# A change to a kernel

A Trainium2 kernel in Tile for eight cores. Each change is traced through the code before it is run; then its result is given, and at the end why.

## The inputs

From the reference program:

~~~python
D_MODEL = 2048
BATCH = 1
SEQ = 256
DEPTH = 1
EPS = 1e-6
SSM_D_INNER = 2 * D_MODEL
SSM_HEAD_DIM = 64
SSM_N_HEADS = SSM_D_INNER // SSM_HEAD_DIM
SSM_N_GROUPS = 8
SSM_HEADS_PER_GROUP = SSM_N_HEADS // SSM_N_GROUPS
SSM_D_STATE = 128
SSM_CONV = 4
SSM_CHUNK = 128
SSM_CONV_DIM = SSM_D_INNER + 2 * SSM_N_GROUPS * SSM_D_STATE
SSM_PROJ = SSM_D_INNER + SSM_CONV_DIM + SSM_N_HEADS
GDN_N_HEADS = 16
GDN_HEAD_K = 128
GDN_HEAD_V = 256
GDN_KEY_DIM = GDN_N_HEADS * GDN_HEAD_K
GDN_VAL_DIM = GDN_N_HEADS * GDN_HEAD_V
GDN_CONV = 4
GDN_CHUNK = 64
GDN_CONV_DIM = 2 * GDN_KEY_DIM + GDN_VAL_DIM
GDN_PROJ = GDN_CONV_DIM + GDN_VAL_DIM + 2 * GDN_N_HEADS
N_BRANCHES = 2
GATE_PROJ = N_BRANCHES * D_MODEL
IN_PROJ = SSM_PROJ + GDN_PROJ + GATE_PROJ
PEER_HEADS = 8
PEER_N_KEYS = 128
PEER_N_EXPERTS = PEER_N_KEYS * PEER_N_KEYS
PEER_D_KEY = 256
PEER_HALF = PEER_D_KEY // 2
PEER_TOPK = 16
PEER_TOKEN_BLOCK = 128
kernel_name = "hybrid_ssd_gdn_peer_block"
~~~

The reference program's inputs, by name, type and shape, before any split over the cores:

~~~text
x: bfloat16 [1, 256, 2048]
mix_norm_w: bfloat16 [1, 2048]
w_in: bfloat16 [1, 2048, 26720]
gate_b: bfloat16 [1, 2, 2048]
ssm_conv_w: bfloat16 [1, 4, 6144]
ssm_conv_b: bfloat16 [1, 6144]
ssm_dt_bias: bfloat16 [1, 64]
ssm_a_log: bfloat16 [1, 64]
ssm_d: bfloat16 [1, 64]
ssm_norm_w: bfloat16 [1, 4096]
gdn_conv_w: bfloat16 [1, 4, 8192]
gdn_dt_bias: bfloat16 [1, 16]
gdn_a_log: bfloat16 [1, 16]
gdn_norm_w: bfloat16 [1, 256]
w_branch_ssm: bfloat16 [1, 4096, 2048]
w_branch_gdn: bfloat16 [1, 4096, 2048]
w_out: bfloat16 [1, 2048, 2048]
ffn_norm_w: bfloat16 [1, 2048]
peer_w_q: bfloat16 [1, 2048, 2048]
peer_sub_keys: bfloat16 [1, 8, 2, 128, 128]
peer_u: bfloat16 [1, 16384, 2048]
peer_v: bfloat16 [1, 16384, 2048]
final_norm_w: bfloat16 [2048]
~~~

## The kernel

This version passes the check below. Parts that the changes do not touch are left out, as marked.

~~~python
from concourse import mybir
import concourse.bass as bass
from concourse.masks import make_identity
from concourse.kernels.custom_comms.mesh import (
    tile_mesh_allgather_device,
    tile_mesh_alltoall_device,
)
ACT = mybir.ActivationFunctionType
ALU = mybir.AluOpType
AX = mybir.AxisListType
F32 = mybir.dt.float32
BF16 = mybir.dt.bfloat16
I32 = mybir.dt.int32
U32 = mybir.dt.uint32
GRP = [list(range(8))]
EPS = 1e-6
GB = 10304
def input_shard_spec():
    c8 = ("core_a", "core_b", "hbm")
    return {
        "w_branch_ssm": (None, None, c8),
        "w_branch_gdn": (None, None, c8),
# ... lines 23 to 35 left out
DBG = None
def kernel(tc, ins, outs):
    nc = tc.nc
    V, S, G, T, SY = nc.vector, nc.scalar, nc.gpsimd, nc.tensor, nc.sync
# ... lines 40 to 42 left out
    def dump(name, ap, shape, dt=F32):
        if DBG is not None:
            d = nc.dram_tensor("dbg_" + name, list(shape), dt)
            G.dma_start(out=d[tuple(slice(None) for _ in shape)], in_=ap)
            DBG.append("dbg_" + name)
    from contextlib import ExitStack
    with ExitStack() as es:
        cst = es.enter_context(tc.tile_pool(name="cst", bufs=1))
        wp = es.enter_context(tc.tile_pool(name="wp", bufs=1))
        ur = es.enter_context(tc.tile_pool(name="ur", bufs=2))
        mid_es = ExitStack()
        mid = mid_es.enter_context(tc.tile_pool(name="mid", bufs=1))
        wk = mid_es.enter_context(tc.tile_pool(name="wk", bufs=2))
        ps = es.enter_context(tc.psum_pool(name="ps", bufs=3))
        ps2 = es.enter_context(tc.psum_pool(name="ps2", bufs=2))
        def rsqrt(x, shape):
            a = wk.tile(list(shape), F32, name="rq_a", tag="rqa", bufs=4)
            b = wk.tile(list(shape), F32, name="rq_b", tag="rqb", bufs=4)
            ai = a[:].bitcast(I32)
            V.tensor_scalar(ai, x.bitcast(I32), 1, None, ALU.logical_shift_right)
            V.tensor_scalar(ai, ai, -1.0, float(0x5F3759DF), ALU.mult, ALU.add)
            for it in range(2):
                V.scalar_tensor_tensor(b[:], a[:], -0.5, a[:], ALU.mult, ALU.mult)
                V.tensor_tensor(b[:], b[:], x, ALU.mult)
                V.scalar_tensor_tensor(x if it == 1 else a[:], b[:], 1.5, a[:], ALU.add, ALU.mult)
        def acc():
            return ps.tile([128, 512], F32, name="acc", tag="acc")
        def ch():
            return ps.tile([128, 512], F32, name="ch", tag="ch")
        def tpb(dt=BF16):
            return ps2.tile([128, 8, 128], dt, name="tpb", tag="tpb")
        def W16(name, slot):
            return wp.tile([128, 8192], BF16, name=name, tag=f"s{slot}")
# ... lines 76 to 79 left out
        for tt in range(2):
            SY.dma_start(out=xs[:, tt, :], in_=xv[:, tt, :])
        cw = ur.tile([4, 2048], BF16, name="cw", tag="u")
# ... lines 83 to 85 left out
        mwr = wk.tile([32, 128], BF16, name="mwr", bufs=1)
        S.dma_start(out=mwr[0:16, :], in_=ins["mix_norm_w"][0].rearrange("(a b) -> a b", a=16))
# ... lines 88 to 91 left out
        wsm = cst.tile([128, 16, 12], BF16, name="wsm")
        SY.dma_start(out=wsm[:, :, 0:8], in_=win[:, :, bass.ds(pid * 8 + 10240, 8)])
        SY.dma_start(out=wsm[:, :, 8:10], in_=win[:, :, bass.ds(pid * 2 + GB + 12304, 2)])
        SY.dma_start(out=wsm[:, :, 10:12], in_=win[:, :, bass.ds(pid * 2 + GB + 12288, 2)])
        sb12 = cst.tile([128, 12], BF16, name="sb12")
        V.memset(sb12[:], 0.0)
        al10 = cst.tile([128, 10], BF16, name="al10")
        SY.dma_start(out=sb12[:, 0:8], in_=ins["ssm_dt_bias"][0].partition_broadcast(128))
        SY.dma_start(out=sb12[:, 8:10], in_=ins["gdn_dt_bias"][0].partition_broadcast(128))
        SY.dma_start(out=al10[:, 0:8], in_=ins["ssm_a_log"][0].partition_broadcast(128))
        SY.dma_start(out=al10[:, 8:10], in_=ins["gdn_a_log"][0].partition_broadcast(128))
        def load_w(cols, t):
            n = sum(w for _, _, w in cols)
            tv = t[:, 0:16 * n].rearrange("p (ko n) -> p ko n", ko=16)
            o = 0
            for base, mul, w in cols:
                for kh in range(2):
                    SY.dma_start(out=tv[:, kh * 8:kh * 8 + 8, o:o + w],
                                 in_=win[:, kh * 8:kh * 8 + 8, bass.ds(pid * mul + base, w)])
                o += w
            return tv
        w_qk = load_w([(GB, 256, 256), (GB + 2048, 256, 256)], W16("w_qk", 0))
        brow = mid.tile([1, 768], BF16, name="brow")
        for (base, w, o) in ((0, 512, 0), (4096, 128, 512), (5120, 128, 640)):
            G.dma_start(out=brow[0:1, o:o + w], in_=scb[:, bass.ds(pid * w + base, w)])
        gnw = cst.tile([128, 256], BF16, name="gnw")
        SY.dma_start(out=gnw[:], in_=ins["gdn_norm_w"][0].partition_broadcast(128))
        itm = ur.tile([128, 1024], I32, name="itm", tag="u")
        iv = itm[:].rearrange("p (a b) -> p a b", a=8)
        skr = iv[:, 7, :].bitcast(BF16).rearrange("p (a b) -> p a b", a=2)
        SY.dma_start(out=skr, in_=ins["peer_sub_keys"][0, 0].rearrange("p k d -> k p d"))
        gbr = cw[0:2, 1792:2048]
        SY.dma_start(out=gbr, in_=ins["gate_b"][0])
# ... lines 125 to 128 left out
        dsk = cst.tile([128, 8], BF16, name="dsk")
        SY.dma_start(out=dsk[:], in_=ins["ssm_d"][0].partition_broadcast(128))
        snw = cst.tile([128, 512], BF16, name="snw")
        SY.dma_start(out=snw[:], in_=ins["ssm_norm_w"][0].partition_broadcast(128))
        w_zs = load_w([(0, 512, 512)], W16("w_zs", 4))
        w_zg = load_w([(GB + 8192, 512, 512)], W16("w_zg", 5))
        w_gt = load_w([(22624, 256, 256), (24672, 256, 256)], W16("w_gt", 6))
        ident = cst.tile([128, 128], BF16, name="ident")
        make_identity(nc, ident[:])
        onesf = cst.tile([128, 128], F32, name="onesf")
        V.memset(onesf[:], 1.0)
        onesb = cst.tile([1, 256], BF16, name="onesb")
        V.memset(onesb[:], 1.0)
        tri = cst.tile([128, 128], F32, name="tri")
        G.affine_select(tri[:], onesf[:], pattern=[[1, 128]], compare_op=ALU.is_ge, fill=0.0, base=0, channel_multiplier=-1)
        maskU = cst.tile([128, 128], BF16, name="maskU")
# ... lines 145 to 147 left out
        G.iota(ii, pattern=[[1, 128]], base=0, channel_multiplier=0)
        G.iota(jj, pattern=[[0, 128]], base=0, channel_multiplier=1)
        iob = cst.tile([128, 128], BF16, name="iob")
        V.tensor_copy(iob[:], ii)
        iof16 = cst.tile([128, 16], F32, name="iof16")
        V.tensor_copy(iof16[:], ii[:, 0:16])
        mixT = cst.tile([128, 16], F32, name="mixT")
        pt = tpb()
        T.transpose(pt[:, 0, 0:16], mwr[0:16, :], ident[0:16, 0:16])
        V.tensor_copy(mixT[:], pt[:, 0, 0:16])
        xnT = bct[:, 4096:8192].rearrange("p (a b) -> p a b", a=16)
        ss = cst.tile([128, 2], F32, name="ss")
        ss2 = cst.tile([128, 2, 2], F32, name="ss2")
        for tt in range(2):
# ... lines 162 to 179 left out
        negA = cst.tile([128, 10], F32, name="negA")
# ... lines 181 to 183 left out
        for tt in range(2):
            for ko in range(16):
                T.matmul(pss[:, tt * 12:tt * 12 + 12], xnT[:, ko, tt * 128:(tt + 1) * 128], wsm[:, ko, :], start=ko == 0, stop=ko == 15)
        sm = cst.tile([128, 2, 12], F32, name="sm")
        V.tensor_tensor(sm[:], pss[:, 0:24].rearrange("p (a b) -> p a b", a=2), sb12[:].unsqueeze(1).to_broadcast([128, 2, 12]), ALU.add)
        sp = cst.tile([128, 2, 10], F32, name="sp")
        S.activation(sp[:], sm[:, :, 0:10], ACT.Softplus)
        beta = cst.tile([128, 2, 2], F32, name="beta")
        S.activation(beta[:], sm[:, :, 10:12], ACT.Tanh, scale=0.5)
        V.tensor_scalar(beta[:], beta[:], 0.5, 0.5, ALU.mult, ALU.add)
        dta = cst.tile([128, 2, 10], F32, name="dta")
        V.tensor_tensor(dta[:], sp[:], negA[:].unsqueeze(1).to_broadcast([128, 2, 10]), ALU.mult)
        pcs = ch()
        for tt in range(2):
            T.matmul(pcs[:, tt * 20:tt * 20 + 10], tri[:], dta[:, tt, :], start=True, stop=True)
            T.matmul(pcs[:, tt * 20 + 10:tt * 20 + 20], onesf[:], dta[:, tt, :], start=True, stop=True)
        cs = cst.tile([128, 2, 20], F32, name="cs")
        V.tensor_copy(cs[:], pcs[:, 0:40].rearrange("p (a b) -> p a b", a=2))
        ecs = cst.tile([128, 2, 10], F32, name="ecs")
        S.activation(ecs[:], cs[:, :, 0:10], ACT.Exp)
        tend = cst.tile([128, 2, 10], F32, name="tend")
        V.tensor_tensor(tend[:], cs[:, :, 10:20], cs[:, :, 0:10], ALU.subtract)
        S.activation(tend[:], tend[:], ACT.Exp)
        def decay(tt, h0, n, d):
            R = ch()
            Rv = R[:, 0:n * 128].rearrange("p (a b) -> p a b", a=n)
            T.matmul(Rv, ident[:], maskU[:].unsqueeze(1).to_broadcast([128, n, 128]), start=True, stop=False)
            for i in range(n):
                T.matmul(Rv[:, i, :], dta[:, tt, h0 + i:h0 + i + 1].to_broadcast([128, 128]), tri[:], start=False, stop=i == n - 1)
            df = wk.tile([128, 4, 128], F32, name="df", tag="f2k", bufs=2)
            V.tensor_tensor(df[:, 0:n, :], Rv, cs[:, tt, h0:h0 + n].unsqueeze(2).to_broadcast([128, n, 128]), ALU.subtract)
            S.activation(d, df[:, 0:n, :], ACT.Exp)
        dec = mid.tile([128, 2, 10, 128], BF16, name="dec")
        for tt in range(2):
            decay(tt, 8, 2, dec[:, tt, 8:10, :])
        cwT = cst.tile([128, 14, 4], F32, name="cwT")
        dgt = W16("diag", 7)
        diag = dgt[:, 0:14 * 4 * 128].rearrange("p (j k c) -> p j k c", j=14, k=4)
        pt = tpb()
# ... lines 223 to 228 left out
        Mk = mid.tile([128, 7, 128], BF16, name="Mk")
# ... lines 230 to 234 left out
        gb = cst.tile([128, 2, 2], F32, name="gb")
        pt = tpb()
        for ct in range(2):
            T.transpose(pt[:, ct, 0:2], gbr[:, ct * 128:(ct + 1) * 128], ident[0:2, 0:2])
            V.tensor_scalar(gb[:, :, ct], pt[:, ct, 0:2], 0.5, None, ALU.mult)
        skT = cst.tile([128, 2, 128], F32, name="skT")
        pt = tpb()
# ... lines 242 to 244 left out
        pT = mid.tile([128, 14, 260], BF16, name="pT")
        G.memset(pT[:, :, 0:3], 0.0)
        ev = [0]
        def evac(o, i):
            ev[0] += 1
            if ev[0] % 2:
                V.tensor_copy(o, i)
            else:
                S.copy(o, i)
        def projT(w, wo, j):
            a = acc()
            for ko in range(16):
                T.matmul(a[:, 0:256], w[:, ko, wo:wo + 128], xnT[:, ko, :], start=ko == 0, stop=ko == 15)
            evac(pT[:, j, 3:259], a[:, 0:256])
        def projN(w, tt):
            a = acc()
            for ko in range(16):
                T.matmul(a[:], xnT[:, ko, tt * 128:(tt + 1) * 128], w[:, ko, :], start=ko == 0, stop=ko == 15)
            return a
        def convN(js, tt, dst, bias):
            a = acc()
            for n, j in enumerate(js):
                sl = a[:, n * 128:(n + 1) * 128]
                for k in range(4):
                    T.matmul(sl, pT[:, j, tt * 128 + k:tt * 128 + k + 128], diag[:, j, k, :], start=k == 0, stop=(k == 3 and not bias))
                if bias:
                    T.matmul(sl, onesb[0:1, 0:128], brow[0:1, (j - 8) * 128:(j - 7) * 128], start=False, stop=True)
            S.activation(dst, a[:, 0:len(js) * 128], ACT.Silu)
        def convT(j, dst):
            a = acc()
            for k in range(4):
                T.matmul(a[:, 0:256], diag[:, j, k, :], pT[:, j, k:k + 256], start=k == 0, stop=False)
            T.matmul(a[:, 0:256], brow[0:1, (j - 8) * 128:(j - 7) * 128], onesb[0:1, :], start=False, stop=True)
            S.activation(dst, a[:, 0:256], ACT.Silu)
        qk = mid.tile([128, 2, 512], BF16, name="qk")
        vv = mid.tile([128, 2, 512], BF16, name="vv")
        xx = mid.tile([128, 2, 512], BF16, name="xx")
        Bn = mid.tile([128, 128], BF16, name="Bn")
        BT = mid.tile([128, 256], BF16, name="BT")
        CT = mid.tile([128, 256], BF16, name="CT")
        for j in range(4):
            projT(w_qk, j * 128, j)
        for tt in range(2):
            for h0 in (0, 4):
                decay(tt, h0, 4, dec[:, tt, h0:h0 + 4, :])
        for tt in range(2):
            convN([0, 1, 2, 3], tt, qk[:, tt, :], False)
        LT = mid.tile([128, 4, 128], BF16, name="LT")
        AT = mid.tile([128, 4, 128], BF16, name="AT")
        kdec = mid.tile([128, 2, 128], BF16, name="kdec")
        gq = mid.tile([128, 2, 2, 128], BF16, name="gq")
        rqk = cst.tile([128, 2, 4], F32, name="rqk")
        rkb = cst.tile([128, 2, 2], F32, name="rkb")
        rkbg = cst.tile([128, 2, 2], F32, name="rkbg")
        rqg = cst.tile([128, 2, 2], F32, name="rqg")
        rke = cst.tile([128, 2, 2], F32, name="rke")
        for tt in range(2):
            sq = wk.tile([128, 512], F32, name="sq", tag="f2k", bufs=2)
# ... lines 303 to 313 left out
            for h in range(2):
                q_ = qk[:, tt, h * 128:(h + 1) * 128]
                k_ = qk[:, tt, 256 + h * 128:256 + (h + 1) * 128]
                nn = wk.tile([128, 5, 128], BF16, name="nn")
# ... lines 318 to 330 left out
                nT = wk.tile([128, 3, 128], BF16, name="nT")
# ... lines 332 to 340 left out
        for tt in range(2):
            L2 = LT[:, tt * 2:tt * 2 + 2, :]
            X = wk.tile([128, 2, 128], BF16, name=f"X{tt}")
            XT = wk.tile([128, 2, 128], BF16, name=f"XT{tt}")
            for k in range(7):
                ck = wk.tile([128, 2, 128], BF16, name=f"ck{tt}", bufs=2)
# ... lines 347 to 357 left out
                P1 = wk.tile([128, 2, 128], BF16, name=f"P1{tt}", tag=f"P1{tt}", bufs=2)
# ... lines 359 to 364 left out
                if k < 6:
                    for i in range(2):
                        T.matmul(z3[:, i, :], XT[:, i, :], P1[:, i, :], start=True, stop=True)
                    Xn = wk.tile([128, 2, 128], BF16, name=f"X{tt}")
                    V.tensor_tensor(Xn[:], X[:], z3, ALU.add)
                XTn = wk.tile([128, 2, 128], BF16, name=f"XT{tt}")
                V.tensor_tensor(XTn[:], XT[:], z2, ALU.add)
                XT = XTn
                if k < 6:
                    X = Xn
            XTs.append(XT)
        yT = cst.tile([128, 2, 2, 4, 128], BF16, name="yT")
# ... lines 377 to 379 left out
        yflat = [t[:].rearrange("p (u r f) -> p u r f", u=2, r=8) for t in (y1_, y0)]
        def finish_y(y, br, tt):
            pt = tpb()
            for j in range(4):
                T.transpose(pt[:, j, :], y[:, j * 128:(j + 1) * 128], ident[:])
            V.tensor_copy(yT[:, br, tt, :, :], pt[:, 0:4, :])
            tile_mesh_allgather_device(tc, yflat[br][:, tt], yT[:, br, tt, :, :].rearrange("p a b -> p (a b)"),
                                       "R p f -> S p R f", replica_groups=GRP)
        for j in range(4):
            projT(w_x, j * 128, 8 + j)
        for j in range(2):
            projT(w_bc, j * 128, 12 + j)
        convN([12], 0, Bn[:], True)
        convT(12, BT[:])
        convT(13, CT[:])
        for tt in range(2):
            convN([8, 9, 10, 11], tt, xx[:, tt, :], True)
        h0 = mid.tile([128, 512], BF16, name="h0")
        ysum = []
        for tt in range(2):
            pcb = ch()
            T.matmul(pcb[:, 0:128], BT[:, tt * 128:(tt + 1) * 128], CT[:, tt * 128:(tt + 1) * 128], start=True, stop=True)
            cb = wk.tile([128, 128], BF16, name="cb")
            V.tensor_copy(cb[:], pcb[:, 0:128])
            x3 = xx[:, tt, :].rearrange("p (a b) -> p a b", a=8)
            xdt = wk.tile([128, 8, 64], BF16, name="xdt", tag="b1k", bufs=4)
            V.tensor_tensor(xdt[:], x3, sp[:, tt, 0:8].unsqueeze(2).to_broadcast([128, 8, 64]), ALU.mult)
            py = ch()
            for q in range(2):
                sc = wk.tile([128, 4, 128], BF16, name="sc", tag="b1k", bufs=4)
                V.tensor_tensor(sc[:], dec[:, tt, q * 4:q * 4 + 4, :], cb[:].unsqueeze(1).to_broadcast([128, 4, 128]), ALU.mult)
                for i in range(4):
                    h = q * 4 + i
                    T.matmul(py[:, h * 64:(h + 1) * 64], sc[:, i, :], xdt[:, h, :], start=True, stop=True)
            y1 = wk.tile([128, 512], F32, name="y1", tag="y1", bufs=2)
            V.tensor_tensor(y1[:].rearrange("p (a b) -> p a b", a=8), x3, dsk[:].unsqueeze(2).to_broadcast([128, 8, 64]), ALU.mult)
            V.tensor_tensor(y1[:], y1[:], py[:], ALU.add)
            if tt == 0:
                xde = wk.tile([128, 8, 64], BF16, name="xde", tag="b1k", bufs=4)
                V.tensor_tensor(xde[:], xdt[:], tend[:, 0, 0:8].unsqueeze(2).to_broadcast([128, 8, 64]), ALU.mult)
                p_h = ch()
                T.matmul(p_h[:], Bn[:], xde[:].rearrange("p a b -> p (a b)"), start=True, stop=True)
                S.copy(h0[:], p_h[:])
            else:
                p_f = ch()
                T.matmul(p_f[:], CT[:, 128:256], h0[:], start=True, stop=True)
                yo = wk.tile([128, 512], F32, name="sq", tag="f2k", bufs=2)
                V.tensor_tensor(yo[:].rearrange("p (a b) -> p a b", a=8), p_f[:].rearrange("p (a b) -> p a b", a=8),
                                ecs[:, 1, 0:8].unsqueeze(2).to_broadcast([128, 8, 64]), ALU.mult)
                V.tensor_tensor(y1[:], y1[:], yo[:], ALU.add)
            ysum.append(y1)
        for j in range(4):
            projT(w_v, j * 128, 4 + j)
        vb = vv
        for tt in range(2):
            convN([4, 5, 6, 7], tt, vv[:, tt, :], False)
            for h in range(2):
                V.tensor_scalar(vb[:, tt, h * 256:(h + 1) * 256], vv[:, tt, h * 256:(h + 1) * 256], beta[:, tt, h:h + 1], None, ALU.mult)
        vn = mid.tile([128, 2, 512], BF16, name="vn")
        S1 = mid.tile([128, 2, 256], BF16, name="S1")
        osum = pT[:].rearrange("p a b -> p (a b)")[:, 0:2048].bitcast(F32).rearrange("p (a b) -> p a b", a=2)
        for tt in range(2):
            rhs = vb[:, 0, :]
            if tt == 1:
                pr = ch()
                for h in range(2):
                    T.matmul(pr[:, h * 256:(h + 1) * 256], gq[:, h, 0, :], S1[:, h, :], start=True, stop=True)
                r = wk.tile([128, 512], BF16, name="r", tag="b1k", bufs=4)
                V.tensor_tensor(r[:], vb[:, 1, :], pr[:], ALU.subtract)
                rhs = r[:]
            pv = ch()
            for h in range(2):
                T.matmul(pv[:, h * 256:(h + 1) * 256], XTs[tt][:, h, :], rhs[:, h * 256:(h + 1) * 256], start=True, stop=True)
            V.tensor_copy(vn[:, tt, :], pv[:])
            if tt == 0:
                p_s = ch()
                for h in range(2):
                    T.matmul(p_s[:, h * 256:(h + 1) * 256], kdec[:, h, :], vn[:, 0, h * 256:(h + 1) * 256], start=True, stop=True)
                S.copy(S1[:], p_s[:].rearrange("p (a b) -> p a b", a=2))
            po = ch()
            for h in range(2):
                sl = po[:, h * 256:(h + 1) * 256]
                if tt == 1:
                    T.matmul(sl, gq[:, h, 1, :], S1[:, h, :], start=True, stop=False)
                T.matmul(sl, AT[:, tt * 2 + h, :], vn[:, tt, h * 256:(h + 1) * 256], start=tt == 0, stop=True)
            oss = wk.tile([128, 2], F32, name="oss")
            for h in range(2):
                jk = wk.tile([128, 512], BF16, name="jk", tag="b1k", bufs=4)
                S.activation(jk[:, 0:256], po[:, h * 256:(h + 1) * 256], ACT.Square, accum_out=oss[:, h:h + 1])
            V.tensor_scalar(oss[:], oss[:], 1.0 / 256, EPS, ALU.mult, ALU.add)
            rsqrt(oss[:], [128, 2])
            for h in range(2):
                V.scalar_tensor_tensor(osum[:, tt, h * 256:(h + 1) * 256], po[:, h * 256:(h + 1) * 256], oss[:, h:h + 1], gnw[:], ALU.mult, ALU.mult)
        for tt in range(2):
            a = projN(w_zs, tt)
            wz = wk.tile([128, 512], BF16, name="wz", tag="b1k", bufs=4)
# ... lines 476 to 478 left out
            oss = wk.tile([128, 2], F32, name="oss")
            jk = wk.tile([128, 512], BF16, name="jk", tag="b1k", bufs=4)
            S.activation(jk[:], y1[:], ACT.Square, accum_out=oss[:, 0:1])
            V.tensor_scalar(oss[:, 0:1], oss[:, 0:1], 1.0 / 512, EPS, ALU.mult, ALU.add)
            rsqrt(oss[:, 0:1], [128, 1])
            y = wk.tile([128, 512], BF16, name="y", tag="b1k", bufs=4)
            V.scalar_tensor_tensor(y[:], y1[:], oss[:, 0:1], snw[:], ALU.mult, ALU.mult)
            finish_y(y, 0, tt)
        for tt in range(2):
            a = projN(w_zg, tt)
            wz = wk.tile([128, 512], BF16, name="wz", tag="b1k", bufs=4)
            S.activation(wz[:], a[:], ACT.Silu)
            y = wk.tile([128, 512], BF16, name="y", tag="b1k", bufs=4)
            V.tensor_tensor(y[:], osum[:, tt, :], wz[:], ALU.mult)
            finish_y(y, 1, tt)
        gT = cst.tile([128, 2, 2, 256], BF16, name="gT")
        for g in (1, 0):
            for ct in range(2):
                a = acc()
                for ko in range(16):
                    T.matmul(a[:, 0:256], w_gt[:, ko, g * 256 + ct * 128:g * 256 + ct * 128 + 128], xnT[:, ko, :], start=ko == 0, stop=ko == 15)
                S.activation(gT[:, g, ct, :], a[:, 0:256], ACT.Tanh, bias=gb[:, g, ct:ct + 1], scale=0.5)
            V.tensor_scalar(gT[:, g, :, :], gT[:, g, :, :], 0.5, 0.5, ALU.mult, ALU.add)
        def load_b(nm, slot):
            tv = W16(nm, slot)[:].rearrange("p (k n) -> p k n", k=32)
            src = ins[nm][0].rearrange("(k p) n -> p k n", p=128)
            for q in range(2):
                SY.dma_start(out=tv[:, q * 16:q * 16 + 16, :], in_=src[:, q * 16:q * 16 + 16, :])
            return tv
        wbs = load_b("w_branch_ssm", 7)
        wbg = load_b("w_branch_gdn", 2)
        xres = cst.tile([128, 512], BF16, name="xres")
        wff = cst.tile([128, 512], BF16, name="wff")
        fwB = cst.tile([128, 512], BF16, name="fwB")
        xw = ins["x"][0].rearrange("(u r t) d -> u r t d", u=2, r=8)
        for b in range(4):
            cols = slice(b * 512, (b + 1) * 512)
            for u in range(2):
                SY.dma_start(out=xres[b * 32 + u * 16:b * 32 + u * 16 + 16, :], in_=ins["x"][0][bass.ds(pid * 16 + u * 128, 16), cols])
            SY.dma_start(out=wff[b * 32:(b + 1) * 32, :], in_=ins["ffn_norm_w"][0, cols].partition_broadcast(32))
            SY.dma_start(out=fwB[b * 32:(b + 1) * 32, :], in_=ins["final_norm_w"][cols].partition_broadcast(32))
        selz = cst.tile([128, 240], BF16, name="selz")
        V.memset(selz[:], 0.0)
        m32 = cst.tile([128, 128], F32, name="m32")
        with nc.allow_low_precision(reason="0/1 sums"):
            V.tensor_reduce(selz[:, 112:128], ident[:].rearrange("p (r c) -> p c r", r=8), AX.X, ALU.add)
            tm32 = wk.tile([128, 32], F32, name="tm32", bufs=1)
            V.tensor_reduce(tm32[:], ident[:].rearrange("p (r c) -> p c r", r=4), AX.X, ALU.add)
        V.tensor_scalar(m32[:].rearrange("p (r c) -> p r c", r=4), tm32[:].unsqueeze(1).to_broadcast([128, 4, 32]), 1.0 / 2048, None, ALU.mult)
        mid_es.close()
        l8 = es.enter_context(tc.tile_pool(name="l8", bufs=1, reuse_waits="tile"))
        wk = es.enter_context(tc.tile_pool(name="wk2", bufs=2, reuse_waits="tile"))
        def A8(name, slot, shape, dt=BF16):
            return l8.tile(shape, dt, name=name, tag=f"l{slot}")
        wo = A8("wo", 2, [128, 2, 2048])
        SY.dma_start(out=wo[:], in_=ins["w_out"][0].rearrange("(c p) n -> p c n", p=128))
        wq = A8("wq", 3, [128, 16, 256])
        SY.dma_start(out=wq[:], in_=ins["peer_w_q"][0].rearrange("(k p) n -> p k n", p=128))
        tm = wk.tile([128, 2, 256], F32, name="tm", tag="t2k", bufs=3)
        for ct in range(2):
            a = ch()
            for k in range(32):
                T.matmul(a[:, 0:256].rearrange("p (u t) -> p u t", u=2), wbs[:, k, ct * 128:(ct + 1) * 128],
                         yall[0][:, :, k // 4, k % 4, :], start=k == 0, stop=k == 31)
            V.tensor_tensor(tm[:, ct, :], a[:, 0:256], gT[:, 0, ct, :], ALU.mult)
        mix = wk.tile([128, 2, 256], BF16, name="mix", bufs=1)
        pw = A8("pw", 0, [128, 2, 2048])
        red2 = A8("red2", 1, [128, 2, 2048])
        for tt in range(2):
            sl = slice(tt * 128, (tt + 1) * 128)
            for ct in range(2):
                a = ch()
                for k in range(32):
                    T.matmul(a[:, 0:128], wbg[:, k, ct * 128:(ct + 1) * 128], yall[1][:, tt, k // 4, k % 4, :], start=k == 0, stop=k == 31)
                t = wk.tile([128, 128], F32, name="tms")
                V.tensor_tensor(t[:], a[:, 0:128], gT[:, 1, ct, sl], ALU.mult)
                V.tensor_tensor(mix[:, ct, sl], t[:], tm[:, ct, sl], ALU.add)
            for b in range(4):
                a = ch()
                for ct in range(2):
                    T.matmul(a[:], mix[:, ct, sl], wo[:, ct, b * 512:(b + 1) * 512], start=ct == 0, stop=ct == 1)
                evac(pw[:, tt, b * 512:(b + 1) * 512], a[:])
            tile_mesh_alltoall_device(tc, red2[:, tt, :], pw[:, tt, :], "R (S t) d -> S (R t) d", replica_groups=GRP)
        ph = ch()
        T.matmul(ph[:], ident[:], xres[:], start=True, stop=False)
        for tt in range(2):
            for b in range(4):
                s = b * 32 + tt * 16
                T.matmul(ph[:], selz[:, 112 - s:240 - s], red2[:, tt, b * 512:(b + 1) * 512], start=False, stop=tt == 1 and b == 3)
        hs1 = wk.tile([128, 1], F32, name="hs1", bufs=1)
        hjk = wk.tile([128, 512], BF16, name="hjk", tag="jk1", bufs=1)
        S.activation(hjk[:], ph[:], ACT.Square, accum_out=hs1[:])
        def tok_rs(s):
            p_ = ch()
            T.matmul(p_[:, 0:1], m32[:], s[:], start=True, stop=True)
            V.tensor_scalar(s[:], p_[:, 0:1], EPS, None, ALU.add)
            rsqrt(s[:], [128, 1])
        tok_rs(hs1)
        hnr = wk.tile([128, 512], BF16, name="hnr", tag="r1", bufs=1)
        V.scalar_tensor_tensor(hnr[:], ph[:], hs1[:], wff[:], ALU.mult, ALU.mult)
        hhl = wk.tile([128, 2, 512], BF16, name="hhl", bufs=1)
        S.copy(hhl[:, 0, :], ph[:])
        hnl = wk.tile([128, 512], BF16, name="hnl", bufs=1)
        pt = tpb()
        for j in range(4):
            T.transpose(pt[:, j, :], hnr[:, j * 128:(j + 1) * 128], ident[:])
        V.tensor_copy(hnl[:], pt[:, 0:4, :].rearrange("p a b -> p (a b)"))
        V.tensor_tensor(hhl[:, 1, :], ph[:], hhl[:, 0, :], ALU.subtract)
        hnT = A8("hnT", 2, [128, 8, 512])
        tile_mesh_allgather_device(tc, hnT[:], hnl[:], "R p f -> S p R f", replica_groups=GRP)
        hv = hnT[:].rearrange("p r (j b t) -> p r j b t", j=4, b=4)
        def hn(ko):
            return hv[:, :, ko % 4, ko // 4, :]
        def v3(a):
            return a.rearrange("p (r t) -> p r t", r=8)
        qT = wk.tile([128, 2, 256], F32, name="qT", tag="t2k", bufs=3)
        for p in range(2):
            a = ch()
            for ko in range(16):
                T.matmul(v3(a[:, 0:256]), wq[:, ko, p * 128:(p + 1) * 128], hn(ko), start=ko == 0, stop=ko == 15)
            S.copy(qT[:, p, :].rearrange("p (u r t) -> p r u t", u=2, r=8), a[:, 0:256].rearrange("p (r u t) -> p r u t", r=8, u=2))
        gall = A8("gall", 3, [128, 2, 128, 16])
        gin = A8("gin", 1, [128, 2, 8, 256])
        def top16(vals, v, ix, n):
            V.max(v[:, 0:8], vals)
            V.max_index(ix[:, 0:8], v[:, 0:8], vals)
            c2 = wk.tile([128, 256], F32, name="c2", tag="t1k", bufs=4)
            V.match_replace(c2[:, 0:n], v[:, 0:8], vals, -3e38)
            V.max(v[:, 8:16], c2[:, 0:n])
            V.max_index(ix[:, 8:16], v[:, 8:16], c2[:, 0:n])
        def route(tt):
            psc = ch()
            for p in range(2):
                T.matmul(psc[:, p * 128:(p + 1) * 128], qT[:, p, tt * 128:(tt + 1) * 128], skT[:, p, :], start=True, stop=True)
            sc = wk.tile([128, 2, 128], F32, name="sc2", tag="t1k", bufs=4)
            S.copy(sc[:], psc[:, 0:256].rearrange("p (a b) -> p a b", a=2))
            v16 = wk.tile([128, 2, 16], F32, name="v16")
            i16 = wk.tile([128, 2, 16], U32, name="i16")
            for p in range(2):
                top16(sc[:, p, :], v16[:, p, :], i16[:, p, :], 128)
            i16f = wk.tile([128, 2, 16], F32, name="i16f")
            V.tensor_copy(i16f[:], i16[:])
            cand = wk.tile([128, 16, 16], F32, name="cand", tag="t1k", bufs=4)
            V.tensor_tensor(cand[:], v16[:, 0, :].unsqueeze(2).to_broadcast([128, 16, 16]),
                            v16[:, 1, :].unsqueeze(1).to_broadcast([128, 16, 16]), ALU.add)
            tv_ = wk.tile([128, 16], F32, name="tv")
            ti_ = wk.tile([128, 16], U32, name="ti")
            top16(cand[:].rearrange("p a b -> p (a b)"), tv_[:], ti_[:], 256)
            info = wk.tile([128, 3, 16], BF16, name="info")
            gx = wk.tile([128, 16], F32, name="gx")
            gs = wk.tile([128, 1], F32, name="gs")
            V.tensor_scalar(gs[:], tv_[:, 0:1], -1.0, None, ALU.mult)
            S.activation(gx[:], tv_[:], ACT.Exp, bias=gs[:])
            ab = wk.tile([128, 2, 16], U32, name="ab")
            V.tensor_scalar(ab[:, 0, :], ti_[:], 4, None, ALU.logical_shift_right)
            V.tensor_scalar(ab[:, 1, :], ti_[:], 15, None, ALU.bitwise_and)
            abf = wk.tile([128, 2, 16], F32, name="abf")
            V.tensor_copy(abf[:], ab[:])
            for w in range(2):
                oh = wk.tile([128, 16, 16], F32, name="oh", tag="t1k", bufs=4)
                V.tensor_tensor(oh[:], abf[:, w, :].unsqueeze(2).to_broadcast([128, 16, 16]),
                                iof16[:].unsqueeze(1).to_broadcast([128, 16, 16]), ALU.is_equal)
                V.tensor_tensor(oh[:], oh[:], i16f[:, w, :].unsqueeze(1).to_broadcast([128, 16, 16]), ALU.mult)
                with nc.allow_low_precision(reason="indices up to 127 are exact in bf16"):
                    V.tensor_reduce(info[:, w, :], oh[:], AX.X, ALU.add)
            gs2 = wk.tile([128, 1], F32, name="gs2")
            V.tensor_reduce(gs2[:], gx[:], AX.X, ALU.add)
            V.reciprocal(gs2[:], gs2[:])
            V.tensor_scalar(info[:, 2, :], gx[:], gs2[:], None, ALU.mult)
            pt = tpb()
            for w in range(3):
                T.transpose(pt[0:16, w, :], info[:, w, :], ident[:])
            i48 = wk.tile([16, 3, 128], BF16, name="i48")
            V.tensor_copy(i48[:], pt[0:16, 0:3, :])
            slot = wk.tile([128, 3, 16], BF16, name="slot")
            tile_mesh_alltoall_device(tc, slot[:], i48[:], "R k v (S t) -> S (R k) v t", replica_groups=GRP)
            slf = wk.tile([128, 3, 16], F32, name="slf")
            V.tensor_copy(slf[:], slot[:])
            for t4 in range(4):
                pg = ch()
                for t in range(4):
                    tk = t4 * 4 + t
                    A_ = wk.tile([128, 128], BF16, name="A_", bufs=3)
                    B_ = wk.tile([128, 128], BF16, name="B_", bufs=3)
                    V.tensor_scalar(A_[:], iob[:], slf[:, 0, tk:tk + 1], slf[:, 2, tk:tk + 1], ALU.is_equal, ALU.mult)
                    G.tensor_scalar(B_[:], iob[:], slf[:, 1, tk:tk + 1], None, ALU.is_equal)
                    T.matmul(pg[:, t * 128:(t + 1) * 128], B_[:], A_[:], start=True, stop=True)
                S.copy(gall[:, tt, :, t4 * 4:t4 * 4 + 4].rearrange("p i t -> p t i"), pg[:].rearrange("p (t i) -> p t i", t=4))
            tile_mesh_alltoall_device(tc, gin[:, tt], gall[:, tt].rearrange("p (s i) t -> p s (i t)", s=8), "R p S f -> S p R f", replica_groups=GRP)
        for tt in range(2):
            route(tt)
        UT = [W16(f"UT{q}", s)[:].rearrange("p (k e) -> p k e", k=16) for q, s in enumerate((3, 6, 7, 4))]
        uv = ins["peer_u"][0].rearrange("(i p) d -> i p d", p=128)
        for i in range(16):
            u = ur.tile([128, 2048], BF16, name="u", tag="u")
            SY.dma_start(out=u[:], in_=uv[i])
            for hf in range(2):
                pt = ps.tile([128, 8, 128], BF16, name="ut", tag="acc")
                for k in range(8):
                    ko = hf * 8 + k
                    T.transpose(pt[:, k, :], u[:, ko * 128:(ko + 1) * 128], ident[:])
                evac(UT[i // 4][:, hf * 8:hf * 8 + 8, (i % 4) * 128:(i % 4 + 1) * 128], pt[:])
        vt = []
        vsrc = ins["peer_v"][0].rearrange("(i p) d -> p i d", p=128)
        for q, s in enumerate((0, 1, 5, 2)):
            tv = W16(f"V{q}", s)[:].rearrange("p (i d) -> p i d", i=4)
            if q >= 2:
                for h in range(2):
                    G.tensor_copy(tv[0:1, h * 2, 0:1], hnT[0:1, 0, 0:1])
            for h in range(2):
                SY.dma_start(out=tv[:, h * 2:h * 2 + 2, :], in_=vsrc[:, q * 4 + h * 2:q * 4 + h * 2 + 2, :])
            vt.append(tv)
        coef = A8("coef", 0, [128, 16, 256])
        for i in range(16):
            a = acc()
            for ko in range(16):
                T.matmul(v3(a[:, 0:256]), UT[i // 4][:, ko, (i % 4) * 128:(i % 4 + 1) * 128], hn(ko), start=ko == 0, stop=ko == 15)
            S.activation(coef[:, i, :].rearrange("p (u r t) -> p r u t", u=2, r=8), a[:, 0:256].rearrange("p (r u t) -> p r u t", r=8, u=2), ACT.Gelu)
        for tt in range(2):
            for i in range(16):
                c3 = coef[:, i, tt * 128:(tt + 1) * 128].rearrange("p (r t) -> p r t", r=8)
                V.tensor_tensor(c3, c3, gin[:, tt].rearrange("p r (i t) -> p r i t", i=16)[:, :, i, :], ALU.mult)
        part = W16("part", 3)[:, 0:4096].rearrange("p (a b) -> p a b", a=2)
        red = A8("red", 2, [128, 2, 2048])
        pf = ch()
        for k in range(2):
            T.matmul(pf[:], ident[:], hhl[:, k, :], start=k == 0, stop=False)
        for tt in range(2):
            for b in range(4):
                a = acc()
                for i in range(16):
                    T.matmul(a[:], coef[:, i, tt * 128:(tt + 1) * 128], vt[i // 4][:, i % 4, b * 512:(b + 1) * 512],
                             start=i == 0, stop=i == 15)
                evac(part[:, tt, b * 512:(b + 1) * 512], a[:])
                if b % 2:
                    sl = slice((b - 1) * 512, (b + 1) * 512)
                    tile_mesh_alltoall_device(tc, red[:, tt, sl], part[:, tt, sl], "R (S t) d -> S (R t) d", replica_groups=GRP)
        for tt in range(2):
            for b in range(4):
                s = b * 32 + tt * 16
                T.matmul(pf[:], selz[:, 112 - s:240 - s], red[:, tt, b * 512:(b + 1) * 512], start=False, stop=tt == 1 and b == 3)
        fss = cst.tile([128, 1], F32, name="fss")
        fjk = wk.tile([128, 512], BF16, name="fjk", tag="jk1", bufs=1)
        S.activation(fjk[:], pf[:], ACT.Square, accum_out=fss[:])
        tok_rs(fss)
        fo = wk.tile([128, 512], BF16, name="fo", tag="r1", bufs=1)
        V.scalar_tensor_tensor(fo[:], pf[:], fss[:], fwB[:], ALU.mult, ALU.mult)
        fall = A8("fall", 3, [128, 8, 512])
        tile_mesh_allgather_device(tc, fall[:], fo[:], "R p f -> S p R f", replica_groups=GRP)
        ov = out[0].rearrange("(u r t) d -> u t r d", u=2, r=8)
        for b in range(4):
            for u in range(2):
                p0 = b * 32 + u * 16
                (SY if u else S).dma_start(out=ov[u][:, :, b * 512:(b + 1) * 512], in_=fall[p0:p0 + 16, :, :])
~~~

## The check

Each version is built for the chip and then run in the instruction-level simulator with its race detector on. The run must end, and the outputs must be finite and agree with the reference within bounds. A version can fail by a data race, a semaphore race, a deadlock, NaN or inf, wrong values, a read of memory that it has not written, or a refusal by the build. The simulator fills memory that was never written with NaN and refuses most reads of bytes that still belong to an earlier tile. Tile gives a tile its slot at its first write; tiles of one tag take their slots in the order in which the code first writes them, while other ready work may be reordered; a deadlock over slots is found when the kernel is built.

## Change 1, to the kernel above

~~~diff
--- before.py
+++ after.py
@@ -491,22 +491,29 @@
             y = wk.tile([128, 512], BF16, name="y", tag="b1k", bufs=4)
             V.tensor_tensor(y[:], osum[:, tt, :], wz[:], ALU.mult)
             finish_y(y, 1, tt)
-        gT = cst.tile([128, 2, 2, 256], BF16, name="gT")
-        for g in (1, 0):
-            for ct in range(2):
-                a = acc()
-                for ko in range(16):
-                    T.matmul(a[:, 0:256], w_gt[:, ko, g * 256 + ct * 128:g * 256 + ct * 128 + 128], xnT[:, ko, :], start=ko == 0, stop=ko == 15)
-                S.activation(gT[:, g, ct, :], a[:, 0:256], ACT.Tanh, bias=gb[:, g, ct:ct + 1], scale=0.5)
-            V.tensor_scalar(gT[:, g, :, :], gT[:, g, :, :], 0.5, 0.5, ALU.mult, ALU.add)
+        uv = ins["peer_u"][0].rearrange("(i p) d -> i p d", p=128)
+        urow = {}
+        def stage_ur(i):
+            t = ur.tile([128, 2048], BF16, name="u", tag="u")
+            SY.dma_start(out=t[:], in_=uv[i])
+            urow[i] = t[:]
+        def stage4(i0, slot):
+            tv = W16(f"ust{i0}", slot)[:].rearrange("p (a d) -> p a d", a=4)
+            for k in range(4):
+                SY.dma_start(out=tv[:, k, :], in_=uv[i0 + k])
+                urow[i0 + k] = tv[:, k, :]
         def load_b(nm, slot):
             tv = W16(nm, slot)[:].rearrange("p (k n) -> p k n", k=32)
             src = ins[nm][0].rearrange("(k p) n -> p k n", p=128)
             for q in range(2):
                 SY.dma_start(out=tv[:, q * 16:q * 16 + 16, :], in_=src[:, q * 16:q * 16 + 16, :])
             return tv
+        stage_ur(0)
+        stage_ur(1)
+        stage4(2, 0)
+        wbg = load_b("w_branch_gdn", 2)
+        stage4(6, 1)
         wbs = load_b("w_branch_ssm", 7)
-        wbg = load_b("w_branch_gdn", 2)
         xres = cst.tile([128, 512], BF16, name="xres")
         wff = cst.tile([128, 512], BF16, name="wff")
         fwB = cst.tile([128, 512], BF16, name="fwB")
@@ -525,15 +532,37 @@
             tm32 = wk.tile([128, 32], F32, name="tm32", bufs=1)
             V.tensor_reduce(tm32[:], ident[:].rearrange("p (r c) -> p c r", r=4), AX.X, ALU.add)
         V.tensor_scalar(m32[:].rearrange("p (r c) -> p r c", r=4), tm32[:].unsqueeze(1).to_broadcast([128, 4, 32]), 1.0 / 2048, None, ALU.mult)
+        gT = cst.tile([128, 2, 2, 256], BF16, name="gT")
         mid_es.close()
         l8 = es.enter_context(tc.tile_pool(name="l8", bufs=1, reuse_waits="tile"))
         wk = es.enter_context(tc.tile_pool(name="wk2", bufs=2, reuse_waits="tile"))
         def A8(name, slot, shape, dt=BF16):
             return l8.tile(shape, dt, name=name, tag=f"l{slot}")
+        ET = mybir.EngineType
+        es.enter_context(tc.manual_schedule(engines={ET.PE, ET.DVE, ET.Activation, ET.SP}))
+        for g in range(2):
+            for ct in range(2):
+                a = acc()
+                for ko in range(16):
+                    T.matmul(a[:, 0:256], w_gt[:, ko, g * 256 + ct * 128:g * 256 + ct * 128 + 128], xnT[:, ko, :], start=ko == 0, stop=ko == 15)
+                S.activation(gT[:, g, ct, :], a[:, 0:256], ACT.Tanh, bias=gb[:, g, ct:ct + 1], scale=0.5)
+            V.tensor_scalar(gT[:, g, :, :], gT[:, g, :, :], 0.5, 0.5, ALU.mult, ALU.add)
         wo = A8("wo", 2, [128, 2, 2048])
         SY.dma_start(out=wo[:], in_=ins["w_out"][0].rearrange("(c p) n -> p c n", p=128))
         wq = A8("wq", 3, [128, 16, 256])
         SY.dma_start(out=wq[:], in_=ins["peer_w_q"][0].rearrange("(k p) n -> p k n", p=128))
+        UT = [None] * 4
+        UTSLOT = (3, 6, 7, 4)
+        def utr(i):
+            q = i // 4
+            if UT[q] is None:
+                UT[q] = W16(f"UT{q}", UTSLOT[q])[:].rearrange("p (k e) -> p k e", k=16)
+            for hf in range(2):
+                pt = ps.tile([128, 8, 128], BF16, name="ut", tag="acc")
+                for k in range(8):
+                    ko = hf * 8 + k
+                    T.transpose(pt[:, k, :], urow[i][:, ko * 128:(ko + 1) * 128], ident[:])
+                evac(UT[q][:, hf * 8:hf * 8 + 8, (i % 4) * 128:(i % 4 + 1) * 128], pt[:])
         tm = wk.tile([128, 2, 256], F32, name="tm", tag="t2k", bufs=3)
         for ct in range(2):
             a = ch()
@@ -559,6 +588,13 @@
                     T.matmul(a[:], mix[:, ct, sl], wo[:, ct, b * 512:(b + 1) * 512], start=ct == 0, stop=ct == 1)
                 evac(pw[:, tt, b * 512:(b + 1) * 512], a[:])
             tile_mesh_alltoall_device(tc, red2[:, tt, :], pw[:, tt, :], "R (S t) d -> S (R t) d", replica_groups=GRP)
+        stage4(10, 5)
+        for i in range(2):
+            utr(i)
+        stage_ur(14)
+        stage_ur(15)
+        for i in range(2, 6):
+            utr(i)
         ph = ch()
         T.matmul(ph[:], ident[:], xres[:], start=True, stop=False)
         for tt in range(2):
@@ -576,17 +612,21 @@
         tok_rs(hs1)
         hnr = wk.tile([128, 512], BF16, name="hnr", tag="r1", bufs=1)
         V.scalar_tensor_tensor(hnr[:], ph[:], hs1[:], wff[:], ALU.mult, ALU.mult)
+        utr(6)
+        utr(7)
         hhl = wk.tile([128, 2, 512], BF16, name="hhl", bufs=1)
-        S.copy(hhl[:, 0, :], ph[:])
         hnl = wk.tile([128, 512], BF16, name="hnl", bufs=1)
         pt = tpb()
         for j in range(4):
             T.transpose(pt[:, j, :], hnr[:, j * 128:(j + 1) * 128], ident[:])
         V.tensor_copy(hnl[:], pt[:, 0:4, :].rearrange("p a b -> p (a b)"))
-        V.tensor_tensor(hhl[:, 1, :], ph[:], hhl[:, 0, :], ALU.subtract)
         hnT = A8("hnT", 2, [128, 8, 512])
         tile_mesh_allgather_device(tc, hnT[:], hnl[:], "R p f -> S p R f", replica_groups=GRP)
+        S.copy(hhl[:, 0, :], ph[:])
+        V.tensor_tensor(hhl[:, 1, :], ph[:], hhl[:, 0, :], ALU.subtract)
         hv = hnT[:].rearrange("p r (j b t) -> p r j b t", j=4, b=4)
+        for i in range(8, 13):
+            utr(i)
         def hn(ko):
             return hv[:, :, ko % 4, ko // 4, :]
         def v3(a):
@@ -599,6 +639,28 @@
             S.copy(qT[:, p, :].rearrange("p (u r t) -> p r u t", u=2, r=8), a[:, 0:256].rearrange("p (r u t) -> p r u t", r=8, u=2))
         gall = A8("gall", 3, [128, 2, 128, 16])
         gin = A8("gin", 1, [128, 2, 8, 256])
+        coef = A8("coef", 0, [128, 16, 256])
+        def umm(i):
+            a = acc()
+            for ko in range(16):
+                T.matmul(v3(a[:, 0:256]), UT[i // 4][:, ko, (i % 4) * 128:(i % 4 + 1) * 128], hn(ko), start=ko == 0, stop=ko == 15)
+            S.activation(coef[:, i, :].rearrange("p (u r t) -> p r u t", u=2, r=8), a[:, 0:256].rearrange("p (r u t) -> p r u t", r=8, u=2), ACT.Gelu)
+        vt = []
+        vsrc = ins["peer_v"][0].rearrange("(i p) d -> p i d", p=128)
+        VSLOT = (5, 2, 0, 1)
+        def vload(p):
+            q, h = divmod(p, 2)
+            if h == 0:
+                vt.append(W16(f"V{q}", VSLOT[q])[:].rearrange("p (i d) -> p i d", i=4))
+            tv = vt[q]
+            SY.dma_start(out=tv[:, h * 2:h * 2 + 2, :], in_=vsrc[:, q * 4 + h * 2:q * 4 + h * 2 + 2, :])
+        def scores(tt):
+            psc = ch()
+            for p in range(2):
+                T.matmul(psc[:, p * 128:(p + 1) * 128], qT[:, p, tt * 128:(tt + 1) * 128], skT[:, p, :], start=True, stop=True)
+            sc = wk.tile([128, 2, 128], F32, name="sc2", tag="t1k", bufs=4)
+            S.copy(sc[:], psc[:, 0:256].rearrange("p (a b) -> p a b", a=2))
+            return sc
         def top16(vals, v, ix, n):
             V.max(v[:, 0:8], vals)
             V.max_index(ix[:, 0:8], v[:, 0:8], vals)
@@ -606,12 +668,7 @@
             V.match_replace(c2[:, 0:n], v[:, 0:8], vals, -3e38)
             V.max(v[:, 8:16], c2[:, 0:n])
             V.max_index(ix[:, 8:16], v[:, 8:16], c2[:, 0:n])
-        def route(tt):
-            psc = ch()
-            for p in range(2):
-                T.matmul(psc[:, p * 128:(p + 1) * 128], qT[:, p, tt * 128:(tt + 1) * 128], skT[:, p, :], start=True, stop=True)
-            sc = wk.tile([128, 2, 128], F32, name="sc2", tag="t1k", bufs=4)
-            S.copy(sc[:], psc[:, 0:256].rearrange("p (a b) -> p a b", a=2))
+        def route(tt, sc):
             v16 = wk.tile([128, 2, 16], F32, name="v16")
             i16 = wk.tile([128, 2, 16], U32, name="i16")
             for p in range(2):
@@ -645,6 +702,9 @@
             V.tensor_reduce(gs2[:], gx[:], AX.X, ALU.add)
             V.reciprocal(gs2[:], gs2[:])
             V.tensor_scalar(info[:, 2, :], gx[:], gs2[:], None, ALU.mult)
+            return info
+        slots = {}
+        def send_info(tt, info):
             pt = tpb()
             for w in range(3):
                 T.transpose(pt[0:16, w, :], info[:, w, :], ident[:])
@@ -652,57 +712,71 @@
             V.tensor_copy(i48[:], pt[0:16, 0:3, :])
             slot = wk.tile([128, 3, 16], BF16, name="slot")
             tile_mesh_alltoall_device(tc, slot[:], i48[:], "R k v (S t) -> S (R k) v t", replica_groups=GRP)
+            slots[tt] = slot
+        def slf_of(tt):
             slf = wk.tile([128, 3, 16], F32, name="slf")
-            V.tensor_copy(slf[:], slot[:])
-            for t4 in range(4):
-                pg = ch()
-                for t in range(4):
-                    tk = t4 * 4 + t
-                    A_ = wk.tile([128, 128], BF16, name="A_", bufs=3)
-                    B_ = wk.tile([128, 128], BF16, name="B_", bufs=3)
-                    V.tensor_scalar(A_[:], iob[:], slf[:, 0, tk:tk + 1], slf[:, 2, tk:tk + 1], ALU.is_equal, ALU.mult)
-                    G.tensor_scalar(B_[:], iob[:], slf[:, 1, tk:tk + 1], None, ALU.is_equal)
-                    T.matmul(pg[:, t * 128:(t + 1) * 128], B_[:], A_[:], start=True, stop=True)
-                S.copy(gall[:, tt, :, t4 * 4:t4 * 4 + 4].rearrange("p i t -> p t i"), pg[:].rearrange("p (t i) -> p t i", t=4))
+            V.tensor_copy(slf[:], slots[tt][:])
+            return slf
+        def gates(tt, slf, t4):
+            pg = ch()
+            for t in range(4):
+                tk = t4 * 4 + t
+                A_ = wk.tile([128, 128], BF16, name="A_", bufs=8)
+                B_ = wk.tile([128, 128], BF16, name="B_", bufs=8)
+                V.tensor_scalar(A_[:], iob[:], slf[:, 0, tk:tk + 1], slf[:, 2, tk:tk + 1], ALU.is_equal, ALU.mult)
+                V.tensor_scalar(B_[:], iob[:], slf[:, 1, tk:tk + 1], None, ALU.is_equal)
+                T.matmul(pg[:, t * 128:(t + 1) * 128], B_[:], A_[:], start=True, stop=True)
+            S.copy(gall[:, tt, :, t4 * 4:t4 * 4 + 4].rearrange("p i t -> p t i"), pg[:].rearrange("p (t i) -> p t i", t=4))
+        def send_gates(tt):
             tile_mesh_alltoall_device(tc, gin[:, tt], gall[:, tt].rearrange("p (s i) t -> p s (i t)", s=8), "R p S f -> S p R f", replica_groups=GRP)
-        for tt in range(2):
-            route(tt)
-        UT = [W16(f"UT{q}", s)[:].rearrange("p (k e) -> p k e", k=16) for q, s in enumerate((3, 6, 7, 4))]
-        uv = ins["peer_u"][0].rearrange("(i p) d -> i p d", p=128)
-        for i in range(16):
-            u = ur.tile([128, 2048], BF16, name="u", tag="u")
-            SY.dma_start(out=u[:], in_=uv[i])
-            for hf in range(2):
-                pt = ps.tile([128, 8, 128], BF16, name="ut", tag="acc")
-                for k in range(8):
-                    ko = hf * 8 + k
-                    T.transpose(pt[:, k, :], u[:, ko * 128:(ko + 1) * 128], ident[:])
-                evac(UT[i // 4][:, hf * 8:hf * 8 + 8, (i % 4) * 128:(i % 4 + 1) * 128], pt[:])
-        vt = []
-        vsrc = ins["peer_v"][0].rearrange("(i p) d -> p i d", p=128)
-        for q, s in enumerate((0, 1, 5, 2)):
-            tv = W16(f"V{q}", s)[:].rearrange("p (i d) -> p i d", i=4)
-            if q >= 2:
-                for h in range(2):
-                    G.tensor_copy(tv[0:1, h * 2, 0:1], hnT[0:1, 0, 0:1])
-            for h in range(2):
-                SY.dma_start(out=tv[:, h * 2:h * 2 + 2, :], in_=vsrc[:, q * 4 + h * 2:q * 4 + h * 2 + 2, :])
-            vt.append(tv)
-        coef = A8("coef", 0, [128, 16, 256])
-        for i in range(16):
-            a = acc()
-            for ko in range(16):
-                T.matmul(v3(a[:, 0:256]), UT[i // 4][:, ko, (i % 4) * 128:(i % 4 + 1) * 128], hn(ko), start=ko == 0, stop=ko == 15)
-            S.activation(coef[:, i, :].rearrange("p (u r t) -> p r u t", u=2, r=8), a[:, 0:256].rearrange("p (r u t) -> p r u t", r=8, u=2), ACT.Gelu)
+        def gate_coef(tt, i):
+            c3 = coef[:, i, tt * 128:(tt + 1) * 128].rearrange("p (r t) -> p r t", r=8)
+            V.tensor_tensor(c3, c3, gin[:, tt].rearrange("p r (i t) -> p r i t", i=16)[:, :, i, :], ALU.mult)
+        sc0 = scores(0)
+        sc1 = scores(1)
+        vload(0)
+        umm(0)
+        info0 = route(0, sc0)
+        umm(1)
+        umm(2)
+        umm(3)
+        send_info(0, info0)
+        umm(4)
+        utr(13)
+        info1 = route(1, sc1)
+        umm(5)
+        utr(14)
+        umm(6)
+        utr(15)
+        send_info(1, info1)
+        umm(7)
+        slf0 = slf_of(0)
+        umm(8)
+        gates(0, slf0, 0)
+        gates(0, slf0, 1)
+        umm(9)
+        gates(0, slf0, 2)
+        umm(10)
+        gates(0, slf0, 3)
+        send_gates(0)
+        for p in range(1, 8):
+            vload(p)
+        slf1 = slf_of(1)
+        umm(11)
+        gates(1, slf1, 0)
+        umm(12)
+        gates(1, slf1, 1)
+        umm(13)
+        gates(1, slf1, 2)
+        umm(14)
+        gates(1, slf1, 3)
+        send_gates(1)
+        umm(15)
         for tt in range(2):
             for i in range(16):
-                c3 = coef[:, i, tt * 128:(tt + 1) * 128].rearrange("p (r t) -> p r t", r=8)
-                V.tensor_tensor(c3, c3, gin[:, tt].rearrange("p r (i t) -> p r i t", i=16)[:, :, i, :], ALU.mult)
+                gate_coef(tt, i)
         part = W16("part", 3)[:, 0:4096].rearrange("p (a b) -> p a b", a=2)
         red = A8("red", 2, [128, 2, 2048])
-        pf = ch()
-        for k in range(2):
-            T.matmul(pf[:], ident[:], hhl[:, k, :], start=k == 0, stop=False)
         for tt in range(2):
             for b in range(4):
                 a = acc()
@@ -713,6 +787,9 @@
                 if b % 2:
                     sl = slice((b - 1) * 512, (b + 1) * 512)
                     tile_mesh_alltoall_device(tc, red[:, tt, sl], part[:, tt, sl], "R (S t) d -> S (R t) d", replica_groups=GRP)
+        pf = ch()
+        for k in range(2):
+            T.matmul(pf[:], ident[:], hhl[:, k, :], start=k == 0, stop=False)
         for tt in range(2):
             for b in range(4):
                 s = b * 32 + tt * 16
~~~

### Trace

1. The hunks, in the diff's order.
 (a) The gT block leaves its place. `stage_ur`, `stage4` and `urow` are added. Rows 0 and 1 of peer_u go to pool `ur` tag "u", rows 2-5 to wp s0 and 6-9 to s1. wbg (s2) is now loaded before wbs (s7).
 (b) gT's cst tile is now allocated just before `mid_es.close()`. `manual_schedule` covers PE, DVE, Activation and SP. The gT matmuls follow it, and `utr` is defined (UT slots 3, 6, 7, 4, PSUM tag "acc").
 (c) After mix come `stage4(10, 5)`, utr 0-5 and `stage_ur(14)`/`(15)`.
 (d) utr 6-12 surround the hnT gather, and the hhl copies move below it.
 (e) coef (l0), `umm`, `vload` (slots 5, 2, 0, 1) and `scores` are added. route is split and returns info.
 (f) A_ and B_ go from bufs=3 to bufs=8 each, and B_ moves from G to V.
 (g) The interleaved sequence replaces the loops. The G copies reading hnT go.
 (h) pf (tag "ch") opens after the part loop.

2. Staged rows: who writes what utr reads? `urow[i]` is set by stage_ur for 0, 1, 14, 15, by stage4(2,0) for 2-5, by stage4(6,1) for 6-9 and by stage4(10,5) for 10-13. All sixteen are covered. First trip: utr(0) reads `urow[0]`, written by the DMA of `uv[0]`. Middle: utr(9) reads ust6 index 3, row `uv[6 + 3]`. Last: utr(15) reads a "u" tile. Tag "u" has two bufs. Rows 14 and 15 are requested after utr(0) and utr(1), the last readers of rows 0 and 1. This closes.

3. Slot 5: does vload(0) close a cycle? It writes V0 in s5, which holds ust10, and `utr(13)` reads row 13 (ust10 index 3) later in the code. SP therefore stands at vload(0) until utr(13). On PE, utr(13) follows sc0, sc1, umm(0)-umm(4) and send_info(0)'s transposes. These need qT, UT0, UT1, hnT and info0, and vload(0) feeds none of them. Its row came from stage4(10,5), ahead of vload(0) on SP. There is a stall but no cycle.

4. Other wp slots. UT0 goes to s3, UT1 to s6 after gT's w_gt reads, UT2 to s7 after the `wbs` matmuls, and UT3 to s4 after both `projN(w_zs, tt)`. V1 takes s2 after mix's wbg reads. V2 and V3 take s0 and s1 after utr(9), and vload 1-7 stand after utr(15). The lines that place y0, y1_, bct, w_x and w_v are left out, so whether s0 or s1 holds a gathered y when stage4 asks for it cannot be read. part in s3 follows umm(3), UT0's last reader.

5. l8 tags. l0: pw, then coef, whose first write in umm(0) follows pw's all-to-all. l1: red2, then gin, after the ph matmuls. l2: wo, hnT, red; red's first write comes after umm(15), hnT's last reader. l3: wq, gall, fall; gates write after the qT matmuls. Every earlier tile has its last access earlier in the code.

6. Tag t1k, four bufs, under a fixed DVE order. sc0 and sc1 take two. route(0) first-writes c2, c2, cand, c2, oh, oh while sc1 stays live until route(1). Can the third c2 need sc1's slot? With strict rotation it would, and DVE would wait on its own later instruction. Tile allocates from a free pool, however, and by then the first two c2 tiles have been read out. Live at once are sc1, cand and one c2, which is three of four. This closes on the free pool.

7. PSUM. Tags acc and ch have three banks each and tpb two, eight in all. The "ut" tile is 8*128*2 = 2048 bytes, one bank. ph stays open from its matmuls to the `hhl[:, 1, :]` subtract; only tok_rs takes another ch between, so two of three are used. pf is read by the Square and by fo, with tok_rs's ch beside it, again two. pf's first matmul has start=True, its last has stop at tt 1, b 3, and no other group lies in its bank.

8. Operands and values. B_ on V: bf16 input, fp32 [128,1] scalar, bf16 output in SBUF; legal. `gate_coef` keeps the old index arithmetic. The bf16 tensor_reduce into info is still inside allow_low_precision. gates(0, slf0, 0..3) and gates(1, slf1, 0..3) cover all 16 token columns each before their send_gates. umm 0-15 each occur once, as do utr 0-15, and umm(12)-(15) follow utr(12)-(15).

9. Removed G copies. They wrote tv[0:1, h*2, 0:1] as a delay behind hnT, and the following DMAs overwrote those bytes. Nothing else hangs on them.

10. Space. A_ and B_ are 128*2 = 256 bytes per buffer, so the change adds 2*5*256 = 2560 bytes per partition to wk2. The Trainium skill's SBUF page gives 224 KiB less a 16 KiB descriptor scratch, 208 KiB = 212992 bytes. Tiles are padded to 32 bytes per partition. Fixed after mid closes: wp 8*16384 = 131072, ur 2*4096 = 8192, l8 4*8192 = 32768; together 172032.

11. The printed cst tiles. wsm 384, sb12, al10 and dsk 96, gnw 512, snw 1024, ident 256, onesf, onesb and tri 1536, maskU and iob 512, iof16 and mixT 128, ss and ss2 64, negA 64, sm, sp, beta and dta 320, cs, ecs and tend 352, cwT 224, gb 32, skT 1024, rqk to rke 160, yT 4096, gT 2048, xres, wff and fwB 3072, selz 480, m32 512, fss 32. Sum 16928.

12. wk2. t2k 6144, mix 1024, tms 1024, hs1 32, jk1 1024, r1 1024, hhl 2048, hnl 1024, t1k 4096, v16, i16 and i16f 768, tv and ti 256, info 192, gx 128, gs and gs2 128, ab and abf 512, i48 1536, slot 192, slf 384, rqa and rqb 256, A_ and B_ 4096. Sum 25888. Total: 172032 + 16928 + 25888 = 214848, which is 1856 bytes over 212992. Before the change it was 212288, 704 bytes under.

13. Does the limit hold against the passing code's other phase? Printed mid tiles sum to 30832: brow 1536, dec 5120, Mk 1792, pT 7280, qk, vv and xx 6144, Bn, BT and CT 1280, LT and AT 2048, kdec 512, gq and h0 2048, vn 2048, S1 1024. The first wk sums to 25792. With cst 16928, wp and ur 139264 the total is 212816, 176 bytes under 212992. Both phases of the passing code fit within 208 KiB, and the new second phase does not. Tiles in left-out lines could only raise these sums. If they add over 176 bytes to the first phase, the builder's real limit lies above 208 KiB, which the printed lines cannot settle.

14. Weighing. The reordering closes on dependencies: steps 3 and 6 hold the sharpest orders, ended by the independence of utr(13) from vload(0) and by the free pool. The fault found is the pool growth in step 12, met at the build before any simulation. A deadlock over slots would rank second, through the unseen y slots or t1k. The forecast is that the build should refuse the kernel for lack of SBUF space, with doubt over the builder's exact limit.

Verdict before the run: the build refuses it (chance of passing: 40 in 100).

### Result

The version was refused by the build.

~~~text
ValueError: Not enough space for pool "wk2" with 25.28125 kb per partition, max_allocated=0 in MemoryType.SB. There was 23.3125 kb per partition left
Pool allocated at kernel.py:538
~~~

## Trying a fix

Step 12 found this fault: its 25888 bytes for wk2 are the message's 25.28125 kb. The 23.3125 kb left are 23872 bytes, so 2016 must go. Each pair of A_ and B_ buffers costs 512, so four pairs fewer, bufs=4 each, suffice.

~~~diff
--- before.py
+++ after.py
@@ -722,6 +722,6 @@
             for t in range(4):
                 tk = t4 * 4 + t
-                A_ = wk.tile([128, 128], BF16, name="A_", bufs=8)
-                B_ = wk.tile([128, 128], BF16, name="B_", bufs=8)
+                A_ = wk.tile([128, 128], BF16, name="A_", bufs=4)
+                B_ = wk.tile([128, 128], BF16, name="B_", bufs=4)
                 V.tensor_scalar(A_[:], iob[:], slf[:, 0, tk:tk + 1], slf[:, 2, tk:tk + 1], ALU.is_equal, ALU.mult)
                 V.tensor_scalar(B_[:], iob[:], slf[:, 1, tk:tk + 1], None, ALU.is_equal)
~~~

wk2 falls by 2048 bytes to 23840, 32 under the 23872 left. Four buffers hold one gates call; a fifth tile waits only for a matmul earlier in the code, so no new slot cycle arises. The remaining risk is what the refusal hid: the left-out y slots against stage4 in s0 and s1, t1k with sc1 live, and V0 in s5 before utr(13). A pass is somewhat likelier than not. Chance of passing: 64 in 100.

The patched version passed the check.

The run confirms that a `wk2` of 23840 bytes fits and that the orders which the forecast feared build and run without a deadlock; the patched version was not run on a chip. The patch cures the fault for the check. It gives up four of the five buffers added to each of `A_` and `B_`, so fewer of their tiles can be in flight, and keeps the rest of the change.

## Why change 1 failed

The build decides by one rule, which its refusal shows: a pool must fit in the space left beside the pools open with it. The pool is charged whole, each tag's largest tile times its buffers, whether or not its tiles are live together. That reading is borne out by the sum over the printed `wk2` tiles. Before the change, `bufs=3` kept `wk2` at 25888 − 2560 = 23328 bytes, which left 544 to spare.

On a chip. The build refuses this version, so no program exists and nothing reaches a chip.

The trace in hindsight. The forecast was right, and for the real cause. Step 12 decided it with its `wk2` sum.

Step 12's "1856 bytes over" is false: the shortfall is 2016. Its "704 bytes under" is also false: 544. Both miss by 160 bytes.

Step 13's 30832 bytes for mid and "176 bytes under" are false by step 10's own padding rule. The 7280 bytes of `pT` pad to 7296, so the printed mid tiles sum to 30848 and the first phase to 212832.

Step 13's doubt about the builder's real limit is settled for this pool, since the message states what was left. The deadlock over slots that step 14 ranks second, through the unseen y slots or t1k, does not occur: the patched version keeps that order and passes.

To carry over. When a change raises `bufs`, adds a tag or enlarges a tile while SBUF is nearly full, add up the pool in bytes, each tag's largest tile times its buffers, together with every pool open at the same time. Here ten extra 256-byte buffers exceeded a margin of 544 bytes.
